# A change to a kernel

A Trainium2 kernel in raw Bass. Each change is traced through the code before it is run; then its result is given, and at the end why.

## The inputs

From the reference program:

~~~python
D_MODEL = 1024
BATCH = 1
SEQ = 2048
DEPTH = 1
CHUNK = 64
ROPE_THETA = 10000.0
EPS = 1e-6
NEG_INF = -1e30
ATT_HEAD_DIM = 64
ATT_WIDTH = D_MODEL // 2
ATT_HEADS = ATT_WIDTH // ATT_HEAD_DIM
ATT_KV_HEADS = ATT_HEADS // 4
ATT_GROUP = ATT_HEADS // ATT_KV_HEADS
KV_WIDTH = ATT_KV_HEADS * ATT_HEAD_DIM
WINDOW = 128
WINDOW_CHUNKS = WINDOW // CHUNK
WIN_KEYS = WINDOW_CHUNKS * CHUNK
HGRN_WIDTH = D_MODEL - ATT_WIDTH
HGRN_EXPAND = 128
HGRN_HEADS = HGRN_WIDTH // HGRN_EXPAND
HGRN_HEAD_K = HGRN_EXPAND
HGRN_HEAD_V = HGRN_WIDTH // HGRN_HEADS
D_MIX = ATT_WIDTH + HGRN_WIDTH
_IN_SIZES = (ATT_WIDTH, KV_WIDTH, KV_WIDTH, ATT_WIDTH,
             HGRN_WIDTH, HGRN_WIDTH, HGRN_WIDTH, HGRN_WIDTH)
P_IN = int(sum(_IN_SIZES))
SPLIT_POINTS = tuple(int(v) for v in np.cumsum(_IN_SIZES)[:-1])
kernel_name = "hybrid_swa_sink_hgrn2_block"
_drawn_inputs = setup_inputs
def setup_inputs(seed: int = 0) -> dict:
    key = jax.random.key(seed)
    ks = jax.random.split(key, 8)
    x = jax.random.normal(ks[0], (BATCH, SEQ, D_MODEL), jnp.float32)
    w_norm_pre = 1.0 + 0.01 * jax.random.normal(ks[1], (DEPTH, D_MODEL), jnp.float32)
    w_in = jax.random.normal(ks[2], (DEPTH, D_MODEL, P_IN), jnp.float32) * D_MODEL ** -0.5
    attn_sinks = 0.5 * jax.random.normal(ks[3], (DEPTH, ATT_HEADS), jnp.float32)
    hgrn_lb = 0.1 * jax.random.normal(ks[4], (DEPTH + 1, HGRN_WIDTH), jnp.float32)
    hgrn_norm = 1.0 + 0.01 * jax.random.normal(ks[5], (DEPTH, HGRN_HEAD_V), jnp.float32)
    w_out = jax.random.normal(ks[6], (DEPTH, D_MIX, D_MODEL), jnp.float32) * D_MIX ** -0.5
    w_norm_post = 1.0 + 0.01 * jax.random.normal(ks[7], (DEPTH, D_MODEL), jnp.float32)
    return {"x": x, "w_norm_pre": w_norm_pre, "w_in": w_in, "attn_sinks": attn_sinks,
            "hgrn_lb": hgrn_lb, "hgrn_norm": hgrn_norm, "w_out": w_out,
            "w_norm_post": w_norm_post}
def setup_inputs(seed=0):
    import zlib
    import numpy as np
    out = dict(_drawn_inputs(seed))
    spreads = {}
    factors = {'w_norm_pre': 3.397, 'attn_sinks': 64.0, 'hgrn_norm': 37.797, 'w_norm_post': 46.243}
    for name, (base, spread) in spreads.items():
        noise = np.random.default_rng([zlib.crc32(name.encode()), seed]).standard_normal(out[name].shape)
        drawn = base * np.exp(spread * noise) if base else spread * noise
        out[name] = __import__('jax').numpy.asarray(drawn.astype(out[name].dtype))
    for name, factor in factors.items():
        out[name] = (out[name] * factor).astype(out[name].dtype)
    return out
~~~

## The kernel

This version passes the check below. Parts that the changes do not touch are left out, as marked.

~~~python
import math
from contextlib import ExitStack
import numpy as np
import concourse.bass as bass
from concourse import mybir
FP32 = mybir.dt.float32
FP32R = mybir.dt.float32r
INT32 = mybir.dt.int32
ALU = mybir.AluOpType
ACT = mybir.ActivationFunctionType
AX = mybir.AxisListType
P = 128
SEQ, D_MODEL = 2048, 1024
N = 512
TILES = SEQ // N
KT = D_MODEL // P
CHUNK = 64
CHUNKS = N // CHUNK
PAIRS = N // P
HEADS = 4
QT = 4
EPS = 1e-6
NEG_INF = -1e30
SCALE = 0.125
ROPE_THETA = 10000.0
K_TILE, V_TILE = 0, 1
# ... lines 27 to 29 left out
WT = OUT0 + KT
ROPE_TILES = [K_TILE] + [Q0 + j for j in range(QT)]
RAW_SLOTS = 4
SPLIT_SLOT = [s for r in (4, 4, 4, 4, 4, 4, 4, 3, 3) for s in range(r)]
SPLIT_SLOT = SPLIT_SLOT * (TILES - 1) + [w % 4 for w in range(WT)]
# ... lines 35 to 37 left out
XSQ = [s for s in range(PAIR0 + 3, OUT0) if (s - 1 - H0) % 4 != 0][:KT]
MIXA = {SCORES0 + CHUNKS + 4: (0, 1), SCORES0 + CHUNKS + 5: (2, 3)}
H_PARTS = {OUT0 + 1: (0, 1, 2), OUT0 + 2: (3, 4, 5), OUT0 + 3: (6, 7)}
XSUM = 2
V_TURN = SCORES0
LAST = [(b, k) for ks in (range(KT - 2), range(KT - 2, KT)) for b in (0, 1) for k in ks] + [(b, k) for b in (2, 3) for k in range(KT)]
def forget(h):
    return H0 + 4 * h
def query(h):
    return H0 + 4 * h + 1
def value(h):
    return H0 + 4 * h + 2
def gate(h):
    return H0 + 4 * h + 3
def out_step(h):
    return gate(h) + (4 if h < HEADS - 1 else 2)
def before(i):
    return next((j for j in range(i - 1, -1, -1) if SPLIT_SLOT[j] == SPLIT_SLOT[i]), None)
def split_at(s):
    return [w for w in (s + 2, s + 3) if w - s == (2 if w % WT in (0, 1, 2, 31, 32, 33) else 3)]
def splits(t, s):
    return [t * WT + w for w in split_at(s) if 2 < t * WT + w < FRESH]
LATE = 6
FRESH = WT + LATE
DVE_LOW = range(3, FRESH)
FIRST_SPLIT = 2
ENTRY = [(w, k - lag, part) for first, last in ((0, 4), (4, 6), (6, 8)) for w in (K_TILE, V_TILE)
         for k in range(first, last + 1) for lag, part in ((0, 0), (1, 1), (1, 2)) if first <= k - lag < last]
Y_POOL = (0, 2)
FOLDED = HEADS - 1
DVE_TURN = 1
FILL = {1: 1, 2: 2}
class Count:
    def __init__(self, sem, per_tile):
        self.sem, self.per_tile = sem, per_tile
    def start(self, engine):
        engine.sem_inc(self.sem, self.per_tile)
    def after(self, tile, i):
        assert -self.per_tile <= i < self.per_tile
        return tile * self.per_tile + (self.per_tile + i + 1)
def hybrid_block(nc, x, x_rows, weights, cos, sin, vectors, w_post, squares, out, kept):
    ctx = ExitStack()
    with ctx:
        def sb(name, shape, dt=FP32):
            return ctx.enter_context(nc.sbuf_tensor(name, [P] + shape, dt))
        def sem(name):
            return ctx.enter_context(nc.semaphore(name))
# ... lines 85 to 135 left out
        bank = [ctx.enter_context(nc.psum_tensor(f"bank{i}", [P, N], FP32)) for i in range(4)]
        head_b = bank[3]
        score_b, turn_b = (ctx.enter_context(nc.psum_tensor(n, [P, 2, N], FP32)) for n in ("score_b", "turn_b"))
        sum_b, att_o, value_b, out_b = turn_b[:, 0, :], turn_b[:, 0, :], turn_b[:, 1, :], turn_b[:, 1, :]
        def acc(w):
            return bank[w % 4 if w <= query(0) else w % 3]
# ... lines 142 to 151 left out
        def count(name, per_tile):
            return Count(sem(name), per_tile)
# ... lines 154 to 189 left out
        def loaded(sems, uses, tile, i, n=1):
            return (sems, tile * (16 * n * uses) + 16 * n * (i + 1))
        def wait_raw(engine, i):
            engine.wait_ge(w_loaded[i % RAW_SLOTS], 16 * (i // RAW_SLOTS + 1))
        def uses(slot, start, end):
            return SPLIT_SLOT[start:end].count(slot)
        def wait_saved(engine, i):
            slot = SPLIT_SLOT[i]
            engine.wait_ge(w_saved[slot], 32 * uses(slot, LATE, min(i, FRESH)))
        def wait_slot(engine, i):
            if before(i) is None:
                return
            tile, v = divmod(before(i), WT)
            if v in (OUT0 + 3, WT - 1):
                engine.wait_ge(y_done.sem, y_done.after(tile, 3 if v == OUT0 + 3 else 7))
            else:
                engine.wait_ge(tile_done.sem, tile_done.after(tile, v - (v > OUT0 + 3)))
        def wait_split(engine, tile, w):
            slot, i = SPLIT_SLOT[tile * WT + w], tile * WT + w
            if i < FRESH:
                engine.wait_ge(lo_split.sem, lo_split.after(tile, w))
            else:
                engine.wait_ge(w_ready[slot], 32 * uses(slot, FRESH, i + 1))
        def v_tok(t, h):
            return v_spare if t >= DVE_TURN and h % 2 else kv_tok[:, 1, :]
        def blocks_done(t, h):
            return (t - DVE_TURN) * HEADS + h + 1
        def square(ap, i, j):
            return by_pair(ap)[32 * i:32 * i + 32, :, 32 * j:32 * j + 32]
        def state_pairs(t):
            return PAIRS if t + 1 < TILES else PAIRS - 1
        def chunk(c, n=1):
            return slice(c * CHUNK, (c + n) * CHUNK)
        def by_pair(ap):
            return ap.rearrange("p (q n) -> p q n", q=PAIRS)
        def pair(p):
            return slice(p * P, (p + 1) * P)
# ... lines 227 to 229 left out
            def load_x(tile, k):
                if k == 0:
                    sp.wait_ge(h_lo_done.sem, h_lo_done.after(tile - 1, -1))
                    sp.wait_ge(x_squared.sem, x_squared.after(tile - 1, -1))
                    sp.wait_ge(finished.sem, finished.after(tile - 2, -1))
                    sp.wait_ge(finished_pool.sem, finished_pool.after(tile - 2, -1))
                sp.dma_start(x_in[:, k:k + 2, :],
                             x[bass.ts(tile, P), k * N:(k + 2) * N].rearrange("p (k n) -> p k n", n=N)).then_inc(x_quarter[k // 2], 16)
            def load_raw(i):
                if i >= RAW_SLOTS:
                    sp.wait_ge(lo_split.sem, lo_split.after(0, 0) + i - RAW_SLOTS)
                w, slot = i % WT, i % RAW_SLOTS
                sp.dma_start(w_raw[:, slot, :, :],
                             weights[w * P:(w + 1) * P, :].rearrange("p (k m) -> p k m", k=KT)).then_inc(w_loaded[slot], 16)
            def save_split(i):
                w, slot = i % WT, SPLIT_SLOT[i]
                sp.wait_ge(lo_split.sem, lo_split.after(0, 0) + i)
                for part, rows in ((w_hi, kept[0]), (w_lo, kept[1])):
                    sp.dma_start(rows[w * P:(w + 1) * P, :].rearrange("p (k m) -> p k m", k=KT),
                                 part[:, slot, :, :].bitcast(FP32)).then_inc(w_saved[slot], 16)
            def load_split(tile, w):
                slot = SPLIT_SLOT[tile * WT + w]
                wait_slot(sp, tile * WT + w)
                wait_saved(sp, tile * WT + w)
                for part, rows in ((w_hi, kept[0]), (w_lo, kept[1])):
                    sp.dma_start(part[:, slot, :, :].bitcast(FP32),
                                 rows[w * P:(w + 1) * P, :].rearrange("p (k m) -> p k m", k=KT)).then_inc(w_ready[slot], 16)
            def load_tables(t):
                sp.wait_ge(roped.sem, roped.after(t - 1, -1))
                sp.dma_start(cos_t[:, :], cos[bass.ts(t, P), :]).then_inc(tables_loaded, 16)
                sp.dma_start(sin_t[:, :], sin[bass.ts(t, P), :]).then_inc(tables_loaded, 16)
            def load_residual(t, half):
                k = half * KT // 2
                if t + 1 < TILES:
                    sp.wait_ge(h_lo_done.sem, h_lo_done.after(t + 1, k + KT // 2 - 1))
                else:
                    sp.wait_ge(h_lo_done.sem, h_lo_done.after(t, -1))
                    sp.wait_ge(x_squared.sem, x_squared.after(t, -1))
                    sp.wait_ge(finished.sem, finished.after(t - 1, -1))
                    sp.wait_ge(finished_pool.sem, finished_pool.after(t - 1, -1))
                sp.dma_start(x_in[:, k:k + KT // 2, :].rearrange("p (b h) n -> p b (h n)", h=2),
                             x_rows[bass.ds(t * N + half * 2 * P, 2 * P), :].rearrange("(b p) f -> p b f", p=P)).then_inc(res_loaded, 16)
            sp.dma_start(vec[:, :], vectors).then_inc(vec_loaded, 16)
            def load_half(w, half):
                k = slice(half * KT // 2, (half + 1) * KT // 2)
                sp.dma_start(w_raw[:, w, k, :], weights[w * P:(w + 1) * P, half * KT // 2 * P:(half + 1) * KT // 2 * P].rearrange(
                    "p (k m) -> p k m", m=P)).then_inc(w_half[w] if half == 0 else w_loaded[w], 16)
            def load_first_x(k):
                sp.dma_start(x_in[:, k:k + 2, :], x[0:P, k * N:(k + 2) * N].rearrange("p (k n) -> p k n", n=N)).then_inc(x_quarter[k // 2], 16)
# ... lines 279 to 316 left out
        def _(pe):
            for c in (tile_done, x_summed, y_done, values_turned, scored, turned, weighed, kv_turned, a_done, u_done, o_done, o_summed):
                c.start(pe)
            def sum_x(tile):
                pe.wait_ge(y_read.sem, y_read.after(tile, -4))
                pe.wait_ge(x_added.sem, x_added.after(tile, KT - 2))
                pe.matmul(sum_b, ones, x_acc[:, :], start=True, stop=True).then_inc(x_summed.sem, 1)
            def products(t, w, m, last):
                k, part = m // 3, m % 3
                s = SPLIT_SLOT[t * WT + w]
                stationary, moving = ((w_hi, h_hi), (w_lo, h_hi), (w_hi, h_lo))[part]
                mm = pe.matmul(acc(w)[:, :], stationary[:, s, k, :], moving[:, k, :],
                               start=(m == 0), stop=(m == 3 * KT - 1), skip_group_check=True)
                if last:
                    mm.then_inc(tile_done.sem, 1)
            def out_product(t, half, k, b, part):
                w = OUT0 + 4 * half + k // 2
                mix, weight = ((mix_hi, w_hi), (mix_lo, w_hi), (mix_hi, w_lo))[part]
                mm = pe.matmul(y_bank[half][b][:, :], mix[:, k, b * P:(b + 1) * P],
                               weight[:, SPLIT_SLOT[t * WT + w], (k % 2) * 4:(k % 2) * 4 + 4, :].rearrange("p a m -> p (a m)"),
                               start=(k == 0 and part == 0), stop=(k == KT - 1 and part == 2), skip_group_check=True)
                if k == KT - 1 and part == 2:
                    mm.then_inc(y_done.sem, 1)
                return mm
            def scores(t, q):
                if q == 0:
                    pe.wait_ge(roped.sem, roped.after(t, QT))
                    pe.wait_ge(y_read.sem, y_read.after(t, -1))
                else:
                    pe.wait_ge(m_sub.sem, m_sub.after(t, q - 1))
                for h in range(HEADS):
                    if gate(h) + 1 == SCORES0 + 2 * q and t < DVE_TURN:
                        pe.wait_ge(kv_ready.sem, kv_ready.after(t, h))
                for odd in range(2):
                    for hp in range(2):
                        for g in range(2):
                            half = slice(64 * g, 64 * g + 64)
                            mm = pe.matmul(score_b[:, g, pair(2 * odd + hp)],
                                           queries[half, hp, 2 * q + odd, :, :].rearrange("p j n -> p (j n)"),
                                           k_slots[half, q:q + PAIRS + odd + 1:PAIRS + odd, :], start=True, stop=True)
                mm.then_inc(scored.sem, 1)
            def turn(t, q):
                pe.wait_ge(gated.sem, gated.after(t, q - 1))
                pe.wait_ge(p_normed.sem, p_normed.after(t, q))
                if q == 0:
                    pe.wait_ge(v_win_ready.sem, v_win_ready.after(t, 0))
                for b in range(8):
                    for j in range(2):
                        half = slice(64 * j, 64 * j + 64)
                        mm = pe.transpose(turn_b[:, j, chunk(b)], probs[half, b, :], ident[half, half])
                mm.then_inc(turned.sem, 1)
            def weigh(t, q):
                pe.wait_ge(p_turned.sem, p_turned.after(t, q))
                for odd in range(2):
                    for g in range(2):
                        i = 4 * g + 2 * odd
                        mm = pe.matmul(att_o[64 * g:64 * g + 64, 2 * P * odd:2 * P * (odd + 1)], v_win[:, 2 * q + odd, 64 * g:64 * g + 64],
                                       probs_t[:, i:i + 2, :].rearrange("p h n -> p (h n)"), start=True, stop=True)
                mm.then_inc(weighed.sem, 1)
            def turn_values(t):
                pe.wait_ge(tile_read.sem, tile_read.after(t, V_TILE))
                pe.wait_ge(y_read.sem, y_read.after(t, -2))
                for p in range(PAIRS):
                    mm = pe.transpose(value_b[:, pair(p)], v_t[:, pair(p)], ident)
                mm.then_inc(values_turned.sem, 1)
            def turn_head(t, h):
                pe.wait_ge(m_sub.sem, m_sub.after(t, PAIRS - 1 if gate(h) >= SCORES0 + CHUNKS else (gate(h) - SCORES0) // 2))
                pe.wait_ge(o_rstd.sem, o_rstd.after(t, h - 2))
                for a, src in enumerate((k_mid, v_r)):
                    for p in range(PAIRS):
                        for j in range(2):
                            half = slice(64 * j, 64 * j + 64)
                            mm = pe.transpose(score_b[:, j, chunk(PAIRS * a + p)], src[half, pair(p)], ident[half, half])
                mm.then_inc(kv_turned.sem, 1)
            def head_scores(t, h):
                pe.wait_ge(k_mid_done.sem, k_mid_done.after(t, h))
                pe.wait_ge(tile_read.sem, tile_read.after(t, value(h)))
                if t < DVE_TURN:
                    turn_head(t, h)
                if t + 1 < TILES or h == 0:
                    pe.wait_ge(carried.sem, carried.after(t, h - 1))
                else:
                    pe.wait_ge(state_done.sem, state_done.after(t, h - 1))
                for p in range(PAIRS):
                    mm = pe.matmul(head_b[:, pair(p)], k_mid[:, pair(p)], q_mid[h % 2][:, pair(p)], start=True, stop=True)
                mm.then_inc(a_done.sem, 1)
            def head_states(t, h):
                pe.wait_ge(kv_ready.sem, kv_ready.after(t, h))
                if t >= DVE_TURN:
                    pe.wait_ge(k_blocks, blocks_done(t, h))
                pe.wait_ge(a_masked.sem, a_masked.after(t, h))
                for p in range(state_pairs(t)):
                    mm = pe.matmul(head_b[:, pair(p)], kv_tok[:, 0, pair(p)], v_tok(t, h)[:, pair(p)], start=True, stop=True)
                mm.then_inc(u_done.sem, 1)
            def head_out(t, h):
                pe.wait_ge(state_done.sem, state_done.after(t, h))
                pe.wait_ge(o_gated.sem, o_gated.after(t, h - 1))
                for p in range(PAIRS):
                    empty = t == 0 and p == 0
                    mm = pe.matmul(out_b[:, pair(p)], v_tok(t, h)[:, pair(p)], a_t[:, pair(p)],
                                   start=True, stop=empty, skip_group_check=True)
                    if not empty:
                        mm = pe.matmul(out_b[:, pair(p)], read_state[:, p, :], q_mid[h % 2][:, pair(p)],
                                       start=False, stop=True, skip_group_check=True)
                mm.then_inc(o_done.sem, 1)
            def head_sum(t, h):
                pe.wait_ge(o_low.sem, o_low.after(t, h))
                if h < FOLDED:
                    pe.wait_ge(o_rstd.sem, o_rstd.after(t, h - 1))
                    pe.matmul(score_b[:, 1, :], ones_r[:, :], o_sq_hi, start=True, stop=True).then_inc(o_summed.sem, 1)
                    return
                if t >= DVE_TURN:
                    pe.wait_ge(m_sub.sem, m_sub.after(t, PAIRS - 1))
                    pe.wait_ge(o_rstd.sem, o_rstd.after(t, h - 1))
                pe.matmul(score_b[:, 1, :], ones_r[:, :], o_sq_hi, start=True, stop=False, skip_group_check=True)
                pe.matmul(score_b[:, 1, :], ones_r[:, :], o_sq_lo, start=False, stop=True,
                          skip_group_check=True).then_inc(o_summed.sem, 1)
            def scores_at(t, h):
                if h == 0:
                    return (gate(0), 14) if t < DVE_TURN else (gate(0) + 1, 4)
                return gate(h), 16 if t == 0 or h == HEADS - 1 else 12
            def between(t, w, m):
                q, odd = divmod(w - SCORES0, 2)
                if w == XSUM and m == (0 if t else 16):
                    pe.wait_ge(stored[1], 32)
                    sum_x(t)
                if w == V_TURN and m == 4:
                    turn_values(t)
                if m == 4 and not odd:
                    if 0 <= q < PAIRS:
                        scores(t, q)
                    if 1 <= q <= PAIRS:
                        turn(t, q - 1)
                if w == out_step(0) and m == scores_at(t, 1)[1]:
                    weigh(t, PAIRS - 1)
                for h in range(HEADS):
                    if w == out_step(h) and m == (scores_at(t, h + 1)[1] if h < HEADS - 1 else 16):
                        head_out(t, h)
                    if (w, m) == scores_at(t, h):
                        head_scores(t, h)
                    if h and w == gate(h) + 1 and m == 20:
                        head_states(t, h)
                    if w == out_step(h) + 1 and m == (20 if h < HEADS - 1 else 18):
                        head_sum(t, h)
                if m == 20 and not odd and 1 <= q < PAIRS:
                    weigh(t, q - 1)
                if w == gate(0) + 1 and m == 20:
                    head_states(t, 0)
            pe.wait_ge(dve_setup, 1)
            for i in range(6):
                pe.matmul(head_b[:, 0:P], ones, ones, start=True, stop=True)
            for t in range(TILES):
                if t == 0:
                    for w, k, part in ENTRY:
                        if k == 0 and part == 0:
                            pe.wait_ge(y_read.sem, y_read.after(0, (2, 3)[w] - 8))
                            pe.wait_ge(hi_half[w], 1)
                        if k == 0 and part == 1:
                            pe.wait_ge(lo_half[w], 1)
                        if k == KT // 2 and part == 0:
                            pe.wait_ge(hi_split.sem, hi_split.after(0, w))
                        if k == KT // 2 and part == 1:
                            wait_split(pe, 0, w)
                        if w == K_TILE and part == 0:
                            for i in range(FILL.get(k, 0)):
                                pe.matmul(head_b[:, 0:P], ones, ones, start=True, stop=True)
                        if part == 0:
                            pe.wait_ge(h_hi_done.sem, h_hi_done.after(0, k))
                        if part == 2:
                            pe.wait_ge(h_lo_done.sem, h_lo_done.after(0, k))
                        products(t, w, 3 * k + part, 3 * k + part == 3 * KT - 1)
                for w in range(0 if t else V_TILE + 1, OUT0):
                    wait_split(pe, t, w)
                    if w < 4:
                        pe.wait_ge(y_read.sem, y_read.after(t, (2, 3, 1, 7)[w] - 8))
                    else:
                        pe.wait_ge(tile_read.sem, tile_read.after(t, w - (4 if w <= query(0) + 3 else 3)))
                    for m in range(3 * KT):
                        if w == 0 and m % 3 == 0:
                            pe.wait_ge(h_lo_done.sem, h_lo_done.after(t, m // 3))
                        between(t, w, m)
                        products(t, w, m, m == 3 * KT - 1)
                pe.wait_ge(mixa_lo.sem, mixa_lo.after(t, QT - 1))
                if t < DVE_TURN:
                    pe.wait_ge(kv_ready.sem, kv_ready.after(t, HEADS - 1))
                order = [(2 * w + i, b) for w in range(3) for b in range(4) for i in range(2)] + [(KT - 2, b) for b in range(4)]
                step = 3 * (KT - 1)
                for i, (k, b) in enumerate(order):
                    for part in range(3):
                        between(t, OUT0 + (3 * i + part) // step, (3 * i + part) % step)
                        if part == 0 and i % 8 == 0:
                            wait_split(pe, t, OUT0 + i // 8)
                        if part == 0 and k == 0 and b:
                            pe.wait_ge(tile_read.sem, tile_read.after(t, OUT0 - 4 + b))
                        if part == 0 and i % 8 == 0 and k == KT - 2:
                            pe.wait_ge(mixh_lo.sem, mixh_lo.after(t, HEADS - 2))
                        mm = out_product(t, 0, k, b, part)
                    if i % 8 == 7:
                        mm.then_inc(tile_done.sem, 1)
                pe.wait_ge(mixh_lo.sem, mixh_lo.after(t, HEADS - 1))
                for b in range(4):
                    for part in range(3):
                        mm = out_product(t, 0, KT - 1, b, part)
                if t + 1 < TILES:
                    for w in range(4):
                        wait_split(pe, t, OUT0 + 4 + w)
                        for b in range(4):
                            for k in (2 * w, 2 * w + 1):
                                for part in range(3):
                                    mm = out_product(t, 1, k, b, part)
                        if w < 3:
                            mm.then_inc(tile_done.sem, 1)
                else:
                    for b, k in LAST:
                        if b == 0 and k % 2 == 0:
                            wait_split(pe, t, OUT0 + 4 + k // 2)
                        for part in range(3):
                            out_product(t, 1, k, b, part)
        @block.scalar
        def _(act):
            for c in (hi_split, swapped, gate_ln, gate_sig, f_ln, f_sig, f_log, f_exp, p_exp, p_turned, v_win_ready, kv_ready,
                      o_squared, o_rstd, mixa_hi, mixh_hi, x_squared, h_hi_done, y_squared, x_rstd, y_rstd, act_step):
                c.start(act)
            act.preload_act_table_set("natural_log_exp_and_others")
            for i in range(2):
                act.dma_start(sq_in[:, i, :], squares[:, i * P:(i + 1) * P]).then_inc(stored[1], 16)
            links = [0]
            def then(tile, instruction):
                instruction.then_inc(act_step.sem, 1)
                act.wait_ge(act_step.sem, act_step.after(tile, links[0]))
                links[0] += 1
            def split_hi(i):
                wait_slot(act, i)
                wait_saved(act, i)
                wait_raw(act, i)
                act.activation(w_hi[:, SPLIT_SLOT[i], :, :], w_raw[:, i % RAW_SLOTS, :, :], ACT.Copy).then_inc(hi_split.sem, 1)
            def log1p_exp(tile, src, dst):
                then(tile, act.activation(dst, src, ACT.Abs))
                then(tile, act.activation(dst, dst, ACT.Exp, scale=-1.0))
                return act.activation(dst, dst, ACT.Ln, bias=1.0)
            def gate_first(t, i):
                act.wait_ge(tile_read.sem, tile_read.after(t, Z0 + i if i < QT else gate(i - QT)))
                act.wait_ge(gate_done.sem, gate_done.after(t, i - 1))
                log1p_exp(t, g_b[:, :], g_a[:, :]).then_inc(gate_ln.sem, 1)
            def gate_second(t, i):
                act.wait_ge(gate_arg.sem, gate_arg.after(t, i))
                act.activation(g_a[:, :], g_a[:, :], ACT.Exp).then_inc(gate_sig.sem, 1)
            def exp_scores(t, q):
                act.wait_ge(m_sub.sem, m_sub.after(t, q))
                act.activation(sink_d[:, :], sink_d[:, :], ACT.Exp, scale=SCALE)
                act.activation(probs[:, :, :], probs[:, :, :], ACT.Exp, scale=SCALE).then_inc(p_exp.sem, 1)
            def round_sums(t, h):
                act.wait_ge(o_folded, t * FOLDED + h + 1)
                act.activation(o_sq_hi, o_sq[:, :], ACT.Copy).then_inc(o_high, 1)
            def place_values(t, h):
                act.wait_ge(v_blocks, blocks_done(t, h))
                act.wait_ge(o_done.sem, o_done.after(t, h - 2))
                for i in range(4):
                    if i == 2 and 1 <= h <= FOLDED:
                        round_sums(t, h - 1)
                    for j in range(4):
                        copy = act.activation(square(v_tok(t, h), j, i), square(f_d[:, :], i, j), ACT.Copy)
                copy.then_inc(kv_ready.sem, 1)
            def rstd(tile, src, dst, width, bias=eps[:, :]):
                then(tile, act.activation(dst, src, ACT.Ln, scale=1.0 / width, bias=bias))
                return act.activation(dst, dst, ACT.Exp, scale=-0.5)
            def square_x(tile, k):
                act.wait_ge(x_quarter[k // 2], 16 * (tile + 1))
                if k:
                    act.wait_ge(x_added.sem, x_added.after(tile, k - 2))
                dst = x_acc if k == 0 else x_sq
                act.activation(dst[:, :], x_in[:, k, :], ACT.Square).then_inc(x_squared.sem, 1)
            def round_h(tile, k):
                act.activation(h_hi[:, k, :], x_in[:, k, :], ACT.Copy, scale=w_pre[:, k:k + 1]).then_inc(h_hi_done.sem, 1)
            def square_y(t, half, b):
                i = 4 * half + b
                act.wait_ge(y_done.sem, y_done.after(t, i))
                act.wait_ge(y_squared.sem, y_squared.after(t, i - 1))
                act.activation(f_c[:, :], y_bank[half][b][:, :], ACT.Square, accum_out=y_sq[:, i:i + 1]).then_inc(y_squared.sem, 1)
            act.wait_ge(vec_loaded, 16)
            act.wait_ge(x_head, 16)
            def first_hi(w, half):
                k = slice(half * KT // 2, (half + 1) * KT // 2)
                act.wait_ge(w_half[w] if half == 0 else w_loaded[w], 16)
                act.activation(w_hi[:, w, k, :], w_raw[:, w, k, :], ACT.Copy).then_inc(hi_half[w] if half == 0 else hi_split.sem, 1)
            round_h(0, 0)
            first_hi(K_TILE, 0)
            for k in range(1, KT):
                act.wait_ge(x_quarter[k // 2], 16)
                round_h(0, k)
                if k == 3:
                    first_hi(V_TILE, 0)
                    first_hi(K_TILE, 1)
                if k == 5:
                    first_hi(V_TILE, 1)
            split_hi(2)
            for k in range(KT):
                act.activation(q_gate[:, k, :], x_in[:, k, :], ACT.Square).then_inc(x_squared.sem, 1)
            for h in range(2):
                act.dma_start(w_post_t[:, h, :], w_post[:, h * N:(h + 1) * N]).then_inc(stored[0], 16)
            act.wait_ge(dve_setup, 2)
            act.activation(lb_e[:, :], lb_e[:, :], ACT.Exp).then_inc(act_setup, 1)
            for t in range(TILES):
                links[0] = 0
                for s in range(WT):
                    q, odd = divmod(s - SCORES0, 2)
                    h, kind = divmod(s - 1 - H0, 4) if H0 < s <= OUT0 else (0, None)
                    z = s - 1 - Z0 if 0 <= s - 1 - Z0 < QT else None
                    if s == XSUM:
                        act.wait_ge(x_summed.sem, x_summed.after(t, 0))
                        rstd(t, sum_b, x_scale[:, :], D_MODEL).then_inc(x_rstd.sem, 1)
                    for k in H_PARTS.get(s, ()) if t + 1 < TILES else ():
                        round_h(t + 1, k)
                    if s == K_TILE + 1:
                        for i in splits(t, s):
                            split_hi(i)
                    if s - 1 in ROPE_TILES:
                        r = ROPE_TILES.index(s - 1)
                        dst = (f_b, f_d)[r % 2]
                        act.wait_ge(tile_done.sem, tile_done.after(t, s - 1))
                        act.wait_ge(roped.sem, roped.after(t, r - 2))
                        act.wait_ge(k_mid_done.sem, k_mid_done.after(t, -1))
                        for b in range(4):
                            copy = act.activation(dst[32 * b:32 * b + 32, :], acc(s - 1)[32 * (b ^ 1):32 * (b ^ 1) + 32, :], ACT.Copy)
                        copy.then_inc(swapped.sem, 1)
                    if z is not None:
                        gate_first(t, z)
                    if kind == 0:
                        act.wait_ge(tile_read.sem, tile_read.after(t, forget(h)))
                        log1p_exp(t, f_b[:, :], f_a[:, :]).then_inc(f_ln.sem, 1)
                    if not odd and 1 <= q <= PAIRS:
                        act.wait_ge(turned.sem, turned.after(t, q - 1))
                        act.activation(probs_t[:, :, :].rearrange("p b (j n) -> p j b n", j=2),
                                       turn_b[:, :, :].rearrange("p j (b n) -> p j b n", b=8), ACT.Copy).then_inc(p_turned.sem, 1)
                    if kind == 1:
                        act.wait_ge(f_scan.sem, f_scan.after(t, h))
                        act.activation(f_b[:, :], f_c[:, :], ACT.Exp, scale=-1.0)
                        act.activation(to_mid[:, h % 2, :], g_mid[:, :], ACT.Exp)
                        act.activation(to_end[:, h % 2, :], by_pair(f_c[:, :])[:, :, P - 1], ACT.Exp)
                        act.activation(f_d[:, :], f_c[:, :], ACT.Exp).then_inc(f_exp.sem, 1)
                    if kind == 3:
                        gate_first(t, QT + h)
                    for head in range(HEADS):
                        if s == gate(head) and t < DVE_TURN:
                            act.wait_ge(kv_turned.sem, kv_turned.after(t, head))
                            act.activation(kv_tok[:, :, :].rearrange("p a (b j n) -> p j (a b) n", j=2, n=CHUNK),
                                           score_b[:, :, :].rearrange("p j (b n) -> p j b n", n=CHUNK), ACT.Copy).then_inc(kv_ready.sem, 1)
                    if z is not None:
                        gate_second(t, z)
                    if kind == 0:
                        act.wait_ge(f_arg.sem, f_arg.after(t, h))
                        act.activation(f_a[:, :], f_a[:, :], ACT.Exp).then_inc(f_sig.sem, 1)
                    if kind == 3:
                        gate_second(t, QT + h)
                    for head in range(HEADS):
                        if s == out_step(head) + 2:
                            act.wait_ge(head_mixed.sem, head_mixed.after(t, head))
                            act.activation(mix_hi[:, QT + head, :], h_mix[:, :], ACT.Copy).then_inc(mixh_hi.sem, 1)
                    for i in splits(t, s) if s > K_TILE + 1 or s + t == 0 else ():
                        split_hi(i)
                    if not odd and 0 <= q < PAIRS:
                        exp_scores(t, q)
                    if kind == 0:
                        act.wait_ge(f_gate.sem, f_gate.after(t, h))
                        act.activation(f_b[:, :], f_b[:, :], ACT.Ln).then_inc(f_log.sem, 1)
                    for head in range(HEADS):
                        if s == out_step(head):
                            if t >= DVE_TURN and head < HEADS - 1:
                                act.wait_ge(v_blocks, blocks_done(t, head + 1))
                            act.wait_ge(o_done.sem, o_done.after(t, head))
                            if head < FOLDED:
                                act.wait_ge(gate_done.sem, gate_done.after(t, QT + head))
                                act.activation(g_b[:, :], out_b, ACT.Square)
                                act.activation(g_a[0:64, :], out_b[64:128, :], ACT.Square)
                                act.activation(g_a[64:128, :], out_b[0:64, :], ACT.Square).then_inc(o_squared.sem, 1)
                            else:
                                act.activation(o_sq_hi, out_b, ACT.Square)
                                act.activation(o_sq[:, :], out_b, ACT.Square).then_inc(o_squared.sem, 1)
                        if s == out_step(head) + 1:
                            act.wait_ge(o_summed.sem, o_summed.after(t, head))
                            rstd(t, score_b[:, 1, :], o_scale[:, :], P).then_inc(o_rstd.sem, 1)
                    for head in range(HEADS):
                        if s == gate(head) and t >= DVE_TURN:
                            place_values(t, head)
                        elif s == gate(head) and 1 <= head <= FOLDED:
                            round_sums(t, head - 1)
                    if s == V_TURN:
                        turned_v = by_pair(value_b)
                        act.wait_ge(values_turned.sem, values_turned.after(t, 0))
                        act.activation(v_win[0:64, 0::2, :], turned_v[0:64, :, :], ACT.Copy)
                        act.activation(v_win[64:128, 2::2, :], turned_v[64:128, 0:PAIRS - 1, :], ACT.Copy)
                        act.activation(v_win[:, 1::2, :], turned_v, ACT.Copy).then_inc(v_win_ready.sem, 1)
                    for j in MIXA.get(s, ()):
                        act.wait_ge(gated.sem, gated.after(t, PAIRS - 1))
                        act.activation(mix_hi[:, j, :], q_gate[:, QT + j, :], ACT.Copy).then_inc(mixa_hi.sem, 1)
                    if s in XSQ and t + 1 < TILES:
                        square_x(t + 1, XSQ.index(s))
                    if s == OUT0 + 4:
                        for b in range(4):
                            square_y(t, 0, b)
                for b in range(4):
                    square_y(t, 1, b)
                    if b == 0:
                        act.wait_ge(y_biased.sem, y_biased.after(t, 0))
                    act.wait_ge(y_squared.sem, y_squared.after(t, 4 + b))
                    rstd(t, y_sq[:, 4 + b:5 + b], y_scale[:, b:b + 1], D_MODEL, y_bias[:, b:b + 1]).then_inc(y_rstd.sem, 1)
                if t + 1 < TILES:
                    for i in splits(t + 1, 0):
                        split_hi(i)
                    for b, cols in ((0, (0, 1)), (1, (0, 1)), (2, (0, 1)), (3, (0,)), (3, (1,))):
                        pieces = sum(2 - (i in Y_POOL) for i in range(b)) + cols[-1] + 1 - (b in Y_POOL)
                        act.wait_ge(finished.sem, finished.after(t, pieces - 1))
                        if b in Y_POOL:
                            act.wait_ge(finished_pool.sem, finished_pool.after(t, b // 2))
                        act.dma_start(out[bass.ds(t * N + b * P, P), cols[0] * N:(cols[-1] + 1) * N].rearrange("p (h n) -> p h n", n=N),
                                      q_gate[:, 2 * b + cols[0]:2 * b + cols[-1] + 1, :]).then_inc(stored[b // 2], 16)
            assert links[0] == act_step.per_tile, links[0]
        @block.vector
        def _(dve):
            for c in (tile_read, roped, gate_arg, f_gate, f_scan, a_masked, state_done, carried, o_gated,
                      head_mixed, m_sub, gated, p_normed, k_mid_done, gate_done, f_arg, f_d_scaled, h_lo_done, y_read, y_biased, finished, dve_step):
                c.start(dve)
            links = [0]
            def then(tile, instruction):
                instruction.then_inc(dve_step.sem, 1)
                dve.wait_ge(dve_step.sem, dve_step.after(tile, links[0]))
                links[0] += 1
            def low_h(tile, k):
                dve.wait_ge(h_hi_done.sem, h_hi_done.after(tile, k))
                dve.scalar_tensor_tensor(h_lo[:, k, :], x_in[:, k, :], w_pre[:, k:k + 1], h_hi[:, k, :],
                                         ALU.mult, ALU.subtract).then_inc(h_lo_done.sem, 1)
            def split_lo(i):
                dve.wait_ge(hi_split.sem, hi_split.after(0, 0) + i)
                if i in (DVE_LOW.start, DVE_LOW.stop):
                    dve.wait_ge(lo_split.sem, lo_split.after(0, 0) + i - 1)
                s = SPLIT_SLOT[i]
                dve.tensor_tensor(w_lo[:, s, :, :], w_raw[:, i % RAW_SLOTS, :, :], w_hi[:, s, :, :], ALU.subtract).then_inc(lo_split.sem, 1)
            dve.memset(ones, 1.0).then_inc(dve_setup, 1)
            dve.memset(by_pair(reset[:, :])[:, :, 1:P], 1.0)
            dve.memset(by_pair(reset[:, :])[:, :, 0:1], 0.0)
            dve.memset(eps[:, :], EPS)
            dve.wait_ge(vec_loaded, 16)
            def first_lo(w, half):
                k = slice(half * KT // 2, (half + 1) * KT // 2)
                dve.wait_ge(*((hi_half[w], 1) if half == 0 else (hi_split.sem, hi_split.after(0, w))))
                dve.tensor_tensor(w_lo[:, w, k, :], w_raw[:, w, k, :], w_hi[:, w, k, :],
                                  ALU.subtract).then_inc(lo_half[w] if half == 0 else lo_split.sem, 1)
            for k in range(KT):
                low_h(0, k)
                if k == 0:
                    first_lo(K_TILE, 0)
                if k == 3:
                    first_lo(V_TILE, 0)
                    first_lo(K_TILE, 1)
                if k == 5:
                    first_lo(V_TILE, 1)
            dve.wait_ge(hi_split.sem, hi_split.after(0, 2))
            dve.tensor_tensor(w_lo[:, 2, :, :], w_raw[:, 2, :, :], w_hi[:, 2, :, :], ALU.subtract).then_inc(lo_split.sem, 1)
            dve.tensor_tensor(lb_m[:, :], lb_in[:, 0:HEADS], lb_in[:, HEADS:], ALU.max).then_inc(lb_step, 1)
            dve.wait_ge(lb_step, 1)
            dve.tensor_tensor(lb_e[:, 0:HEADS], lb_in[:, 0:HEADS], lb_m[:, :], ALU.subtract)
            dve.tensor_tensor(lb_e[:, HEADS:], lb_in[:, HEADS:], lb_m[:, :], ALU.subtract).then_inc(dve_setup, 1)
            for k in range(2, KT, 2):
                dve.wait_ge(x_squared.sem, x_squared.after(0, k + 1))
                if k > 2:
                    dve.wait_ge(sum_step, k // 2 - 1)
                dve.tensor_tensor(q_gate[:, 0:2, :], q_gate[:, 0:2, :], q_gate[:, k:k + 2, :], ALU.add).then_inc(sum_step, 1)
            dve.wait_ge(sum_step, KT // 2 - 1)
            dve.tensor_tensor(x_acc[:, :], q_gate[:, 0, :], q_gate[:, 1, :], ALU.add).then_inc(x_added.sem, x_added.per_tile)
            dve.wait_ge(act_setup, 1)
            dve.tensor_tensor(lb_m[:, :], lb_e[:, 0:HEADS], lb_e[:, HEADS:], ALU.add).then_inc(lb_step, 1)
            dve.wait_ge(lb_step, 2)
            dve.reciprocal(lb_m[:, :], lb_m[:, :]).then_inc(lb_step, 1)
            dve.wait_ge(lb_step, 3)
            dve.tensor_tensor(lb[:, :], lb_e[:, 0:HEADS], lb_m[:, :], ALU.mult).then_inc(lb_step, 1)
            dve.wait_ge(lb_step, 4)
            dve.tensor_scalar(lb_rest[:, :], lb[:, :], -1.0, 1.0, ALU.mult, ALU.add)
            dve.tensor_scalar(sink8[:, :], sink_in, 1.0 / SCALE, None, ALU.mult)
            dve.wait_ge(stored[1], 32)
            dve.wait_ge(pool_setup, 1)
            def per_chunk(ap):
                return ap.rearrange("p (c n) -> p c n", n=CHUNK)
            def rope_turn(t, r):
                a, b = ((f_a, f_b), (f_c, f_d))[r % 2]
                if r == 0:
                    dve.wait_ge(tables_loaded, t * 32 + 32)
                    dve.wait_ge(x_rstd.sem, x_rstd.after(t, 0))
                    dve.tensor_tensor(cos_t[:, :], cos_t[:, :], x_scale[:, :], ALU.mult)
                    then(t, dve.tensor_tensor(sin_t[:, :], sin_t[:, :], x_scale[:, :], ALU.mult))
                dve.wait_ge(swapped.sem, swapped.after(t, r))
                dve.wait_ge(k_mid_done.sem, k_mid_done.after(t, -1))
                dve.tensor_tensor(a[:, :], acc(ROPE_TILES[r])[:, :], cos_t[:, :], ALU.mult).then_inc(tile_read.sem, 1)
                then(t, dve.tensor_tensor(b[:, :], b[:, :], sin_t[:, :], ALU.mult))
                if r == 0:
                    split = lambda ap: ap.rearrange("p (i s n) -> p s i n", s=2, n=CHUNK)
                    last = dve.tensor_tensor(k_t[:, :, 0:PAIRS, :], split(a[:, :]), split(b[:, :]), ALU.add)
                else:
                    dve.wait_ge(stored[0], t * 32 + 32)
                    last = dve.tensor_tensor(queries[:, (r - 1) // 2, :, (r - 1) % 2, :], per_chunk(a[:, :]),
                                             per_chunk(b[:, :]), ALU.add)
                last.then_inc(roped.sem, 1)
            def gate_scale(t, w, i):
                dve.wait_ge(tile_done.sem, tile_done.after(t, w))
                dve.wait_ge(gate_done.sem, gate_done.after(t, i - 1))
                if i > QT:
                    dve.wait_ge(o_folded, t * FOLDED + i - QT)
                dve.tensor_tensor(g_b[:, :], acc(w)[:, :], x_scale[:, :], ALU.mult).then_inc(tile_read.sem, 1)
            def gate_first(t, i):
                dve.wait_ge(gate_ln.sem, gate_ln.after(t, i))
                dve.scalar_tensor_tensor(g_a[:, :], g_b[:, :], 0.0, g_a[:, :], ALU.min, ALU.subtract).then_inc(gate_arg.sem, 1)
            def gate_second(t, i, dst):
                dve.wait_ge(gate_sig.sem, gate_sig.after(t, i))
                if i < QT:
                    dve.tensor_tensor(dst, g_b[:, :], g_a[:, :], ALU.mult).then_inc(gate_done.sem, 1)
                else:
                    dve.scalar_tensor_tensor(dst, g_b[:, :], w_head, g_a[:, :], ALU.mult, ALU.mult).then_inc(gate_done.sem, 1)
            def mask_head(t, h):
                dve.wait_ge(a_done.sem, a_done.after(t, h))
                if t:
                    dve.tensor_scalar(read_state[:, 0, :], carry[:, h, :], to_mid[:, h % 2, 0:1], None, ALU.mult)
                dve.copy_predicated(by_pair(a_t[:, :]), causal.unsqueeze(1).broadcast_to([P, PAIRS, P]),
                                    by_pair(head_b[:, :])).then_inc(a_masked.sem, 1)
# ... lines 839 to 855 left out
            def turn_keys(t, h):
                dve.wait_ge(k_mid_done.sem, k_mid_done.after(t, h))
                dve.wait_ge(u_done.sem, u_done.after(t, h - 1))
                for i in range(4):
                    for j in range(4):
                        last = dve.transpose(square(kv_tok[:, 0, :], j, i), square(k_mid[:, :], i, j))
                last.then_inc(k_blocks, 1)
            def gate_head(t, h):
                dve.wait_ge(gate_done.sem, gate_done.after(t, QT + h))
                dve.wait_ge(o_squared.sem, o_squared.after(t, h))
                dve.wait_ge(mixh_lo.sem, mixh_lo.after(t, h - 1))
                dve.tensor_tensor(h_mix[:, :], out_b, z_r[:, :], ALU.mult).then_inc(o_gated.sem, 1)
            def mix_head(t, h):
                dve.wait_ge(o_rstd.sem, o_rstd.after(t, h))
                dve.wait_ge(o_gated.sem, o_gated.after(t, h))
                dve.tensor_tensor(h_mix[:, :], h_mix[:, :], o_scale[:, :], ALU.mult).then_inc(head_mixed.sem, 1)
# ... lines 872 to 893 left out
            def softmax_sums(t, q):
                dve.wait_ge(p_exp.sem, p_exp.after(t, q))
                then(t, dve.reduce_sum(s_sum[:, :], probs[:, :, :], axis=AX.X))
                then(t, dve.tensor_tensor(s_sum[:, :], s_sum[:, :], sink_d[:, :], ALU.add))
                then(t, dve.reciprocal(s_inv[:, :], s_sum[:, :]))
                dve.tensor_tensor(probs[:, :, :], probs[:, :, :], s_inv[:, :].unsqueeze(2).broadcast_to([P, 8, P]),
                                  ALU.mult).then_inc(p_normed.sem, 1)
            def copy_y(t, half, b):
                dve.wait_ge(y_squared.sem, y_squared.after(t, 4 * half + b))
                dve.tensor_tensor(q_gate[:, 2 * b + half, :], y_bank[half][b][:, :], w_post_t[:, half, :], ALU.mult).then_inc(y_read.sem, 1)
            for t in range(TILES):
                links[0] = 0
                for s in range(WT):
# ... lines 907 to 914 left out
                    if kind == 3:
                        gate_scale(t, gate(h_of), QT + h_of)
                    if kind == 0:
                        dve.wait_ge(tile_done.sem, tile_done.after(t, forget(h_of)))
# ... lines 919 to 924 left out
                    for h in range(HEADS):
                        if s == out_step(h) + 1:
                            gate_head(t, h)
                        if s == out_step(h) + 2:
                            mix_head(t, h)
                            if h == HEADS - 1:
# ... lines 931 to 966 left out
                    for h in range(HEADS):
                        if s == out_step(h) - 1 and h < HEADS - 1:
                            carry_head(t, h)
                    if kind == 1:
# ... lines 971 to 991 left out
                    if kind == 0:
# ... lines 993 to 995 left out
                        dve.tensor_tensor(by_pair(f_c[:, :]), by_pair(f_c[:, :]), g_mid[:, :].unsqueeze(2).broadcast_to([P, PAIRS, P]),
                                          ALU.subtract).then_inc(f_scan.sem, 1)
                    if s == gate(0) and t >= DVE_TURN:
                        turn_keys(t, 0)
                    for i in splits(t, s):
# ... lines 1001 to 1017 left out
        def _(pool):
# ... lines 1019 to 1021 left out
            def split_lo(i):
                pool.wait_ge(hi_split.sem, hi_split.after(0, 0) + i)
                if i in (DVE_LOW.start, DVE_LOW.stop):
                    pool.wait_ge(lo_split.sem, lo_split.after(0, 0) + i - 1)
                s = SPLIT_SLOT[i]
                pool.tensor_tensor(w_lo[:, s, :, :], w_raw[:, i % RAW_SLOTS, :, :], w_hi[:, s, :, :], ALU.subtract).then_inc(lo_split.sem, 1)
            def add_x(tile, k):
                pool.wait_ge(x_squared.sem, x_squared.after(tile, k))
                pool.wait_ge(x_added.sem, x_added.after(tile, k - 2))
                pool.tensor_tensor(x_acc[:, :], x_acc[:, :], x_sq[:, :], ALU.add).then_inc(x_added.sem, 1)
# ... lines 1032 to 1037 left out
            for t in range(TILES):
                for s in range(WT):
                    q, odd = divmod(s - SCORES0, 2)
                    h_of, kind = divmod(s - 1 - H0, 4) if H0 < s <= OUT0 else (0, None)
                    for h in range(HEADS):
                        if s == out_step(h) and h < FOLDED:
                            pool.wait_ge(o_squared.sem, o_squared.after(t, h))
                            if t >= DVE_TURN:
# ... lines 1046 to 1048 left out
                            pool.tensor_tensor(o_sq[:, :], g_b[:, :], g_a[:, :], ALU.add).then_inc(o_folded, 1)
                            pool.wait_ge(o_high, t * FOLDED + h + 1)
                            pool.tensor_tensor(o_sq_hi[64:128, :], o_sq[64:128, :], o_sq_hi[64:128, :], ALU.subtract).then_inc(o_low.sem, 1)
                            pool.wait_ge(o_low.sem, o_low.after(t, h))
                        elif s == out_step(h) + 1 and h == FOLDED:
                            pool.wait_ge(o_squared.sem, o_squared.after(t, h))
                            pool.tensor_tensor(o_sq_lo, o_sq[:, :], o_sq_hi, ALU.subtract).then_inc(o_low.sem, 1)
# ... lines 1056 to 1060 left out
                    for h in range(HEADS):
                        if s == out_step(h) + 3 and h < HEADS - 1:
                            pool.wait_ge(mixh_hi.sem, mixh_hi.after(t, h))
                            pool.tensor_tensor(mix_lo[:, QT + h, :], h_mix[:, :], mix_hi[:, QT + h, :],
# ... lines 1065 to 1076 left out
def weight_tiles(w_in, w_out):
    head = lambda start, j: slice(start + 64 * j, start + 64 * j + 64)
    starts = np.cumsum([0, 512, 128, 128, 512, 512, 512, 512])
    q_a, k_a, v_a, z_a, q_r, f_r, i_r, z_r = (int(v) for v in starts)
    columns = [w_in[:, k_a:k_a + P], w_in[:, v_a:v_a + P]]
    for start in (q_a, z_a):
        columns += [w_in[:, head(start, j + QT * g)] for j in range(QT) for g in range(2)]
    for h in range(HEADS):
        columns += [w_in[:, start + P * h:start + P * (h + 1)] for start in (f_r, q_r, i_r, z_r)]
    columns = np.concatenate(columns, axis=1).reshape(KT, P, OUT0, P).transpose(2, 1, 0, 3)
    rows = [w_out[head(0, j + QT * g)] for j in range(QT) for g in range(2)] + [w_out[512:]]
    rows = np.concatenate(rows, axis=0).reshape(4, 2, P, 2, N).transpose(3, 0, 2, 1, 4)
    return np.concatenate([columns.reshape(OUT0 * P, KT * P), rows.reshape(KT * P, KT * P)], axis=0)
def rope_tables():
    half = 32
    inv = np.float32(ROPE_THETA) ** (-np.arange(half, dtype=np.float32) / np.float32(half))
    angle = inv[:, None] * np.arange(SEQ, dtype=np.float32)[None, :]
    cos, sin = np.cos(angle), np.sin(angle)
    cos, sin = np.concatenate([cos] * 4, axis=0), np.concatenate([-sin, sin, -sin, sin], axis=0)
    tiled = lambda a: np.ascontiguousarray(a.reshape(P, TILES, N).transpose(1, 0, 2).reshape(TILES * P, N), dtype=np.float32)
    return tiled(cos), tiled(sin)
def kernel(x, w_norm_pre, w_in, attn_sinks, hgrn_lb, hgrn_norm, w_out, w_norm_post):
# ... lines 1099 to 1117 left out
    aps = [nc.dram_tensor(name, a.shape, FP32, kind="ExternalInput").ap() for name, a in arrays.items()]
    out = nc.dram_tensor("out", (SEQ, D_MODEL), FP32, kind="ExternalOutput").ap()
    kept = [nc.dram_tensor(f"kept_{part}", (WT * P, KT * P), FP32, kind="Internal").ap() for part in ("hi", "lo")]
# ... lines 1121 to 1124 left out
~~~

## The check

Each version is built for the chip and then run in the instruction-level simulator with its race detector on. The run must end, and the outputs must be finite and agree with the reference within bounds. A version can fail by a data race, a semaphore race, a deadlock, NaN or inf, wrong values, a read of memory that it has not written, or a refusal by the build. The simulator fills memory that was never written with NaN and refuses most reads of bytes that still belong to an earlier tile. The race detector takes semaphore waits and drains, with what follows from them, as order. Queue order serves between TensorE's matmuls and transposes, except in the row-tile case below; on another engine it does not order a compute instruction's write after an earlier compute instruction's read, whatever the distance. It also counts as data races, when nothing orders them, two engines on one PSUM bank and 32-partition quadrant, reads included; two matmuls from different row tiles of one tiling mode into one bank and quadrant; and two Pool instructions in which different Q7 cores both read or both write the same 16 partitions, the cores being counted from each operand's start partition. A wait on an engine's compute instruction covers its earlier compute instructions. Most reads of SBUF or PSUM bytes last written under another tensor's name are refused, padding included.

## Change 1, to the kernel above

~~~diff
--- before.py
+++ after.py
@@ -454,9 +454,9 @@
                         head_out(t, h)
                     if (w, m) == scores_at(t, h):
                         head_scores(t, h)
-                    if h and w == gate(h) + 1 and m == 20:
+                    if h and w == gate(h) + 1 and m == 16:
                         head_states(t, h)
-                    if w == out_step(h) + 1 and m == (20 if h < HEADS - 1 else 18):
+                    if w == out_step(h) + 1 and m == (23 if h < HEADS - 1 else 18):
                         head_sum(t, h)
                 if m == 20 and not odd and 1 <= q < PAIRS:
                     weigh(t, q - 1)
@@ -572,8 +572,6 @@
                 act.wait_ge(v_blocks, blocks_done(t, h))
                 act.wait_ge(o_done.sem, o_done.after(t, h - 2))
                 for i in range(4):
-                    if i == 2 and 1 <= h <= FOLDED:
-                        round_sums(t, h - 1)
                     for j in range(4):
                         copy = act.activation(square(v_tok(t, h), j, i), square(f_d[:, :], i, j), ACT.Copy)
                 copy.then_inc(kv_ready.sem, 1)
@@ -698,7 +696,7 @@
                     for head in range(HEADS):
                         if s == gate(head) and t >= DVE_TURN:
                             place_values(t, head)
-                        elif s == gate(head) and 1 <= head <= FOLDED:
+                        if s == gate(head) and 1 <= head <= FOLDED:
                             round_sums(t, head - 1)
                     if s == V_TURN:
                         turned_v = by_pair(value_b)
~~~

### Trace

1. Hunks in order.
 - PE `between`, first line: `head_states` for h ≥ 1 moves from m 20 to m 16 of w = gate(h)+1. It reads kv_tok, v_tok, writes head_b (bank 3), increments u_done.
 - PE `between`, second line: `head_sum` for h < 3 moves from m 20 to m 23 of w = out_step(h)+1; h = 3 keeps m 18. It reads o_sq_hi, writes score_b[:, 1], increments o_summed.
 - ACT `place_values`: `round_sums(t, h-1)` leaves the middle of the copies.
 - ACT step loop: `elif` becomes `if`, so for t ≥ 1 `round_sums` follows `place_values`.

2. Tile numbers. SPLIT_SLOT's base list has 4·7 + 3·2 = 34 entries, one per weight tile, so WT = 34. `WT = OUT0 + KT` with KT = 8 gives OUT0 = 26. `weight_tiles` builds 2 + 8 + 16 = 26 column tiles, the heads last, so H0 = 10. Then gate(h) = 13, 17, 21, 25 and out_step(h) = 17, 21, 25, 27.

3. Hunk 1, head_states. For h = 1 it runs at w = 18, m 16, after `head_scores(1)` at (17, 16) for t = 0 or (17, 12) later. It still waits `kv_ready.after(t, h)` and `a_masked.after(t, h)`, so operands are written and head_b has been read by copy_predicated. It now precedes head_sum(0), where before the h loop put head_sum(0) first. Could its waits need head_sum(0)? kv_ready(1) comes from ACT step 17; ACT waits for o_summed(0) only at step 18. The position of the mask_head call on DVE is left out, so that side stays open. For h = 3 it runs at w = 26, m 16.

4. Hunk 2, head_sum. Which (w, m) pairs does `between` receive?
 - For w < 26: `for m in range(3 * KT)`, so m is 0..23. head_sum(0) is at (18, 23) and head_sum(1) at (22, 23); both are met, on the tile's last product.
 - For w ≥ 26: `step = 3 * (KT - 1)` = 21 and the call is `between(t, OUT0 + (3 * i + part) // step, (3 * i + part) % step)`. `order` has 24 + 4 = 28 entries, so 3i+part is 0..83; w is 26..29 and m is 0..20.
 - head_sum(2) needs w = out_step(2)+1 = 26 and h = 2 < HEADS-1, hence m = 23. No call has (26, 23). The old m = 20 was the last value of that range. head_sum(2) is never issued, in any tile.
 - head_sum(3) at (28, 18) is 2·21 + 18 = 60, i = 20, part 0: still issued.

5. Who waits for the missing increment? In tile 0, `o_summed` has four increments per tile; `start` sets it to 4, and heads 0 and 1 take it to 6. ACT at s = out_step(2)+1 = 26 does `act.wait_ge(o_summed.sem, o_summed.after(t, head))`, which is 0·4 + 4 + 2 + 1 = 7. Only head_sum(3) could supply it.
 head_sum(3) begins with `pe.wait_ge(o_low.sem, o_low.after(t, h))`. That fourth o_low of the tile comes from Pool's `o_sq_lo` subtraction, after `o_squared.after(t, 3)`. o_squared for head 3 is incremented by ACT at s = out_step(3) = 27, behind the stuck wait of s = 26. So ACT waits for PE, PE for Pool, and Pool for ACT.
 Is there another o_low source that could fill in? Pool's folded branch increments it once each for h = 0, 1, 2, no more. The cycle closes in tile 0, independent of timing. If PE stopped earlier on some other wait, o_summed would still be short.

6. Hunks 3 and 4. In tile 0, t < DVE_TURN, so the `if` runs only round_sums, as the `elif` did. For t ≥ 1, round_sums still waits `o_folded` and increments o_high after place_values at the same step. Pool waits `o_high` before rewriting part of o_sq_hi; place_values needs v_blocks and o_done(h-2). Its DVE producer is left out. These tiles are never reached in any case.

7. Before the hang, could tile 0 show a race? head_sum(0) writes score_b bank 1 after o_low(0). That follows o_high from ACT's round_sums at s = 17, which stands behind ACT's read of score_b for kv_ready(1), and that wait covers earlier ACT work. The reordered head_states writes bank 3, a different bank. Nothing else moves to an earlier access in the printed lines.

8. Forecast: the certain fault is the missing head_sum(2), since m = 23 does not exist in the 21-product output steps. ACT then waits for o_summed = 7 at step 26 of tile 0 for ever. The unseen mask_head position could only add another hang. A deadlock is expected.

Verdict before the run: it deadlocks (chance of passing: 2 in 100).

### Result

The version deadlocked.

~~~text
DeadlockException: Deadlock detected!
simulate(): machine quiescent with 41 timeline(s) still parked — deadlock:
  core 0 I-1808: parked on SemWait { wait: SyncWait { sync_type: semaphore, id: 188, ant_name: Some("o_low"), wait_mode: sem_ge_imm, wait_value: Some(8), wait_reg: None }, receive_overhead_ns: 29 }
  core 0 I-201: parked on SemWait { wait: SyncWait { sync_type: semaphore, id: 173, ant_name: Some("h_lo_done"), wait_mode: sem_ge_imm, wait_value: Some(20), wait_reg: None }, receive_overhead_ns: 0 }
  core 0 I-5798: parked on SemWait { wait: SyncWait { sync_type: semaphore, id: 138, ant_name: Some("o_summed"), wait_mode: sem_ge_imm, wait_value: 
~~~

## Trying a fix

Steps 4 and 5 found it: the o_low wait for 8 is head_sum(3) in tile 0, and the o_summed entry, its value cut off, fits ACT. Head 2 needs an m within 0..20; 20 is its latest slot, while heads 0 and 1 keep 23.

~~~diff
--- before.py
+++ after.py
@@ -457,5 +457,5 @@
                     if h and w == gate(h) + 1 and m == 16:
                         head_states(t, h)
-                    if w == out_step(h) + 1 and m == (23 if h < HEADS - 1 else 18):
+                    if w == out_step(h) + 1 and m == (23, 23, 20, 18)[h]:
                         head_sum(t, h)
                 if m == 20 and not odd and 1 <= q < PAIRS:
~~~

All four head_sum calls now exist: (18, 23), (22, 23), (26, 20) and (28, 18), so o_summed reaches 7 and then 8 in tile 0. head_states at m 16 still precedes the previous head's sum. That hangs only if DVE's left-out mask_head or key turn stands behind mix_head of the previous head, which is unlikely since mix_head comes a step later. In later tiles round_sums follows place_values, with no printed dependency back. Chance of passing: 88 in 100.

The patched version passed the check.

The run confirms that all four sums are issued and that the reordered `head_states` and `round_sums` pass; the patched version was not run on a chip. The patch cures the fault and gives up only the later slot for head 2, whose sum stays at m 20. A small m at w 27 would also be reached, but that was not tried. The remark before this run that a hang over DVE was unlikely rested on left-out call positions. No run tested the other hunks alone.

## Why change 1 failed

The rule comes from the code: an instruction selected by `==` on a loop index is issued only if the loop reaching it takes that value. Before the change m = 20 protected head 2, since it lies inside `range(3 * KT)` and is also the last value of `% step`. A chip would hang as well: the Trainium skill's hang-debugging page lists unsatisfiable semaphore waits as a cause.

The trace in hindsight. Step 4 decided it by recounting the output loop, and step 5 closed the cycle; the printed `o_low` wait matches its account of PE in `head_sum(3)`. Step 3 stayed open because the place of the `mask_head` call is left out; the patched version keeps `head_states` at m 16 and passes, so the check finds no fault there. Step 6 rested partly on the left-out producer of `v_blocks`; the patched version also keeps `round_sums` after `place_values`.

To carry over. When a call selected by equality on a loop index is moved, check for each case that the loop reaching it takes that value; here head 2, unlike heads 0 and 1, falls in a loop of 21 products per step instead of 24, and its increment disappears.
